# Tensor-engine accumulation extended to 20 slots of the second gathered block, with a second merge from PSUM and swapped sweep banks

A Trainium2 kernel in raw Bass, reviewed for correctness before it was run.

## The reference

~~~python
import math, functools
import jax, jax.numpy as jnp
from jax import lax
import numpy as np
D_MODEL = 1024
BATCH = 1
SEQ = 512
DEPTH = 1
DEC_BATCH = 1
DEC_SEQ = 64
PAST_LEN = 1024
CHUNK = 64
Q_BLOCK = 128
FOX_HEADS = D_MODEL // 128
FOX_DH = 64
DIFF_HEADS = D_MODEL // 256
DIFF_DH = 64
FOX_W = FOX_HEADS * FOX_DH
DIFF_W = DIFF_HEADS * 2 * DIFF_DH
MIX_W = FOX_W + DIFF_W
IN_W = 3 * FOX_W + FOX_HEADS + 3 * DIFF_W
REL_BUCKETS = 32
REL_MAX_DIST = 128
PEER_HEADS = 8
PEER_KEYS = 128
PEER_EXPERTS = PEER_KEYS * PEER_KEYS
PEER_QDIM = 256
PEER_TOPK = 16
PEER_BLOCK = 128
LN_EPS = 1e-5
NEG_INF = -1e30
DEEP_ALPHA = (2 * DEPTH) ** 0.25
DEEP_BETA = (8 * DEPTH) ** -0.25
kernel_name = "hybrid_fox_diffattn_peer_stream_step"
def _layer_norm(x, g, b):
    xf = x.astype(jnp.float32)
    mu = jnp.mean(xf, -1, keepdims=True)
    var = jnp.mean(jnp.square(xf - mu), -1, keepdims=True)
    return ((xf - mu) * lax.rsqrt(var + LN_EPS) * g.astype(jnp.float32) + b.astype(jnp.float32)).astype(x.dtype)
def _rms_norm(x, g):
    xf = x.astype(jnp.float32)
    return (xf * lax.rsqrt(jnp.mean(jnp.square(xf), -1, keepdims=True) + LN_EPS) * g.astype(jnp.float32)).astype(x.dtype)
def _rel_bucket(rel):
    half = REL_BUCKETS // 2
    max_exact = half // 2
    ret = jnp.where(rel > 0, half, 0)
    n = jnp.abs(rel)
    nf = jnp.maximum(n, 1).astype(jnp.float32)
    large = max_exact + (jnp.log(nf / max_exact) / math.log(REL_MAX_DIST / max_exact) * (half - max_exact)).astype(jnp.int32)
    large = jnp.minimum(large, half - 1)
    return ret + jnp.where(n < max_exact, n, large)
def _sweep(block_fn, n_q):
    qblk = min(Q_BLOCK, n_q)
    nblk = n_q // qblk
    out = lax.map(lambda i: block_fn(i * qblk, qblk), jnp.arange(nblk))
    out = jnp.moveaxis(out, 0, 1)
    return out.reshape(out.shape[0], n_q, *out.shape[3:])
def _fox_attend(q, k, v, d_q, d_k, q_off):
    pos_k = jnp.arange(k.shape[1])
    d_qT = jnp.swapaxes(d_q, 1, 2)
    d_kT = jnp.swapaxes(d_k, 1, 2)
    scale = FOX_DH ** -0.5
    def block(s, qblk):
        qb = lax.dynamic_slice_in_dim(q, s, qblk, 1)
        dqb = lax.dynamic_slice_in_dim(d_qT, s, qblk, 2)
        pos_q = q_off + s + jnp.arange(qblk)
        logits = jnp.einsum('bqhd,bkhd->bhqk', qb, k, preferred_element_type=jnp.float32) * scale
        logits = logits + (dqb[..., :, None] - d_kT[..., None, :])
        mask = pos_k[None, :] <= pos_q[:, None]
        p = jax.nn.softmax(jnp.where(mask, logits, NEG_INF), axis=-1)
        return jnp.einsum('bhqk,bkhd->bqhd', p.astype(v.dtype), v)
    return _sweep(block, q.shape[1])
def _diff_attend(q1, q2, k1, k2, v, lam, rel_table, q_off):
    pos_k = jnp.arange(k1.shape[1])
    scale = DIFF_DH ** -0.5
    def block(s, qblk):
        pos_q = q_off + s + jnp.arange(qblk)
        bias = jnp.moveaxis(rel_table[_rel_bucket(pos_k[None, :] - pos_q[:, None])], -1, 0).astype(jnp.float32)
        mask = (pos_k[None, :] // CHUNK) <= (pos_q[:, None] // CHUNK)
        def probs(qx, kx):
            qb = lax.dynamic_slice_in_dim(qx, s, qblk, 1)
            lg = jnp.einsum('bqhd,bkhd->bhqk', qb, kx, preferred_element_type=jnp.float32) * scale + bias
            return jax.nn.softmax(jnp.where(mask, lg, NEG_INF), axis=-1)
        w = probs(q1, k1) - lam * probs(q2, k2)
        return jnp.einsum('bhqk,bkhe->bqhe', w.astype(v.dtype), v)
    return _sweep(block, q1.shape[1])
def _token_mixers(x, past, layer_idx, w_in, b_f, lam_q1, lam_k1, lam_q2, lam_k2, subln_g, w_out, rel_table):
    B, T, _ = x.shape
    h = x @ w_in
    cuts = [FOX_W, 2 * FOX_W, 3 * FOX_W, 3 * FOX_W + FOX_HEADS,
            3 * FOX_W + FOX_HEADS + DIFF_W, 3 * FOX_W + FOX_HEADS + 2 * DIFF_W]
    fq, fk, fv, fg, dq, dk, dv = jnp.split(h, cuts, axis=-1)
    fq = fq.reshape(B, T, FOX_HEADS, FOX_DH)
    fk = fk.reshape(B, T, FOX_HEADS, FOX_DH)
    fv = fv.reshape(B, T, FOX_HEADS, FOX_DH)
    logf = jax.nn.log_sigmoid(fg.astype(jnp.float32) + b_f.astype(jnp.float32))
    dq = dq.reshape(B, T, DIFF_HEADS, 2, DIFF_DH)
    dk = dk.reshape(B, T, DIFF_HEADS, 2 * DIFF_DH)
    dv = dv.reshape(B, T, DIFF_HEADS, 2 * DIFF_DH)
    if past is None:
        fk_all, fv_all, logf_all, dk_all, dv_all = fk, fv, logf, dk, dv
    else:
        c_fk, c_fv, c_lf, c_dk, c_dv = past
        fk_all = jnp.concatenate([c_fk, fk], axis=1)
        fv_all = jnp.concatenate([c_fv, fv], axis=1)
        logf_all = jnp.concatenate([c_lf.astype(jnp.float32), logf], axis=1)
        dk_all = jnp.concatenate([c_dk, dk], axis=1)
        dv_all = jnp.concatenate([c_dv, dv], axis=1)
    P = fk_all.shape[1] - T
    d_cum = jnp.cumsum(logf_all, axis=1)
    fox = _fox_attend(fq, fk_all, fv_all, d_cum[:, P:], d_cum, P)
    lam_init = 0.8 - 0.6 * math.exp(-0.3 * layer_idx)
    lam = (jnp.exp(jnp.sum(lam_q1.astype(jnp.float32) * lam_k1.astype(jnp.float32)))
           - jnp.exp(jnp.sum(lam_q2.astype(jnp.float32) * lam_k2.astype(jnp.float32))) + lam_init)
    dk_all = dk_all.reshape(dk_all.shape[0], dk_all.shape[1], DIFF_HEADS, 2, DIFF_DH)
    diff = _diff_attend(dq[..., 0, :], dq[..., 1, :], dk_all[..., 0, :], dk_all[..., 1, :], dv_all, lam, rel_table, P)
    diff = _rms_norm(diff, subln_g) * (1.0 - lam_init)
    mixed = jnp.concatenate([fox.reshape(B, T, FOX_W), diff.reshape(B, T, DIFF_W)], axis=-1)
    return mixed @ w_out, (fk, fv, logf, dk, dv)
def _peer(x, w_pq, sub_keys, u_tab, v_tab):
    B, T, D = x.shape
    n = B * T
    pad = (-n) % PEER_BLOCK
    xb = jnp.pad(x.reshape(n, D), ((0, pad), (0, 0))).reshape(-1, PEER_BLOCK, D)
    def block(xs):
        q = (xs @ w_pq).reshape(PEER_BLOCK, PEER_HEADS, 2, PEER_QDIM // 2)
        sc = jnp.einsum('thpd,hpnd->thpn', q, sub_keys, preferred_element_type=jnp.float32)
        s, i = lax.top_k(sc, PEER_TOPK)
        cand = (s[:, :, 0, :, None] + s[:, :, 1, None, :]).reshape(PEER_BLOCK, PEER_HEADS, PEER_TOPK * PEER_TOPK)
        cidx = (i[:, :, 0, :, None] * PEER_KEYS + i[:, :, 1, None, :]).reshape(PEER_BLOCK, PEER_HEADS, PEER_TOPK * PEER_TOPK)
        top, sel = lax.top_k(cand, PEER_TOPK)
        eidx = jnp.take_along_axis(cidx, sel, axis=-1)
        g = jax.nn.softmax(top, axis=-1)
        hid = jnp.einsum('td,thkd->thk', xs, u_tab[eidx])
        a = (g * jax.nn.gelu(hid.astype(jnp.float32), approximate=False)).astype(xs.dtype)
        return jnp.einsum('thk,thkd->td', a, v_tab[eidx])
    y = lax.map(block, xb).reshape(-1, D)[:n]
    return y.reshape(B, T, D)
def _trunk(x, past, w_in, b_f, lam_q1, lam_k1, lam_q2, lam_k2, subln_g, w_out, rel_bias,
           ln1_g, ln1_b, ln2_g, ln2_b, peer_wq, peer_subkeys, peer_u, peer_v):
    rows = []
    for l in range(DEPTH):
        past_l = None if past is None else tuple(c[l] for c in past)
        attn, new = _token_mixers(x, past_l, l, w_in[l], b_f[l], lam_q1[l], lam_k1[l], lam_q2[l], lam_k2[l],
                                  subln_g[l], w_out[l], rel_bias)
        x = _layer_norm(DEEP_ALPHA * x + attn, ln1_g[l], ln1_b[l])
        x = _layer_norm(DEEP_ALPHA * x + _peer(x, peer_wq[l], peer_subkeys[l], peer_u[l], peer_v[l]), ln2_g[l], ln2_b[l])
        rows.append(new)
    stacked = [jnp.stack(r, axis=0) for r in zip(*rows)]
    return x, stacked
def setup_inputs(seed: int = 0) -> dict:
    key = jax.random.key(seed)
    ks = jax.random.split(key, 32)
    f32 = jnp.float32
    nrm = lambda k, shape, s=1.0: jax.random.normal(k, shape, f32) * s
    col_scale = jnp.concatenate([
        jnp.ones((2 * FOX_W,), f32), jnp.full((FOX_W,), DEEP_BETA, f32),
        jnp.ones((FOX_HEADS + 2 * DIFF_W,), f32), jnp.full((DIFF_W,), DEEP_BETA, f32)])
    return {
        "x_prompt": nrm(ks[0], (BATCH, SEQ, D_MODEL)),
        "x_sample": nrm(ks[1], (DEC_BATCH, DEC_SEQ, D_MODEL)),
        "cache_fox_k": nrm(ks[2], (DEPTH, DEC_BATCH, PAST_LEN, FOX_HEADS, FOX_DH)),
        "cache_fox_v": nrm(ks[3], (DEPTH, DEC_BATCH, PAST_LEN, FOX_HEADS, FOX_DH), DEEP_BETA),
        "cache_fox_logf": jax.nn.log_sigmoid(jax.random.uniform(ks[4], (DEPTH, DEC_BATCH, PAST_LEN, FOX_HEADS), f32, 1.0, 5.0)),
        "cache_diff_k": nrm(ks[5], (DEPTH, DEC_BATCH, PAST_LEN, DIFF_HEADS, 2 * DIFF_DH)),
        "cache_diff_v": nrm(ks[6], (DEPTH, DEC_BATCH, PAST_LEN, DIFF_HEADS, 2 * DIFF_DH), DEEP_BETA),
        "w_in": nrm(ks[7], (DEPTH, D_MODEL, IN_W), D_MODEL ** -0.5) * col_scale,
        "b_f": jax.random.uniform(ks[8], (DEPTH, FOX_HEADS), f32, 1.0, 4.0),
        "lam_q1": nrm(ks[9], (DEPTH, DIFF_DH), 0.1),
        "lam_k1": nrm(ks[10], (DEPTH, DIFF_DH), 0.1),
        "lam_q2": nrm(ks[11], (DEPTH, DIFF_DH), 0.1),
        "lam_k2": nrm(ks[12], (DEPTH, DIFF_DH), 0.1),
        "subln_g": 1.0 + nrm(ks[13], (DEPTH, 2 * DIFF_DH), 0.02),
        "w_out": nrm(ks[14], (DEPTH, MIX_W, D_MODEL), MIX_W ** -0.5 * DEEP_BETA),
        "rel_bias": nrm(ks[15], (REL_BUCKETS, DIFF_HEADS), 0.5),
        "ln1_g": 1.0 + nrm(ks[16], (DEPTH, D_MODEL), 0.02),
        "ln1_b": nrm(ks[17], (DEPTH, D_MODEL), 0.02),
        "ln2_g": 1.0 + nrm(ks[18], (DEPTH, D_MODEL), 0.02),
        "ln2_b": nrm(ks[19], (DEPTH, D_MODEL), 0.02),
        "peer_wq": nrm(ks[20], (DEPTH, D_MODEL, PEER_HEADS * PEER_QDIM), D_MODEL ** -0.5),
        "peer_subkeys": nrm(ks[21], (DEPTH, PEER_HEADS, 2, PEER_KEYS, PEER_QDIM // 2), (PEER_QDIM // 2) ** -0.5),
        "peer_u": nrm(ks[22], (DEPTH, PEER_EXPERTS, D_MODEL), D_MODEL ** -0.5),
        "peer_v": nrm(ks[23], (DEPTH, PEER_EXPERTS, D_MODEL), DEEP_BETA),
    }
def reference(x_prompt, x_sample, cache_fox_k, cache_fox_v, cache_fox_logf, cache_diff_k, cache_diff_v,
              w_in, b_f, lam_q1, lam_k1, lam_q2, lam_k2, subln_g, w_out, rel_bias,
              ln1_g, ln1_b, ln2_g, ln2_b, peer_wq, peer_subkeys, peer_u, peer_v):
    y_prompt, (p_fk, p_fv, p_lf, p_dk, p_dv) = _trunk(
        x_prompt, None, w_in, b_f, lam_q1, lam_k1, lam_q2, lam_k2, subln_g, w_out, rel_bias,
        ln1_g, ln1_b, ln2_g, ln2_b, peer_wq, peer_subkeys, peer_u, peer_v)
    y_sample, (s_fk, s_fv, s_lf, s_dk, s_dv) = _trunk(
        x_sample, (cache_fox_k, cache_fox_v, cache_fox_logf, cache_diff_k, cache_diff_v),
        w_in, b_f, lam_q1, lam_k1, lam_q2, lam_k2, subln_g, w_out, rel_bias,
        ln1_g, ln1_b, ln2_g, ln2_b, peer_wq, peer_subkeys, peer_u, peer_v)
    return (y_prompt, y_sample, p_fk, p_fv, p_lf, p_dk, p_dv, s_fk, s_fv, s_lf, s_dk, s_dv)
_drawn_inputs = setup_inputs
def setup_inputs(seed=0):
    import zlib
    import numpy as np
    out = dict(_drawn_inputs(seed))
    spreads = {}
    factors = {'cache_fox_logf': 12.473,
     'lam_q1': 3.017,
     'lam_k1': 4.803,
     'subln_g': 2.709,
     'ln2_g': 8.337,
     'ln2_b': 8.215,
     'cache_fox_k': 2.668}
    for name, (base, spread) in spreads.items():
        noise = np.random.default_rng([zlib.crc32(name.encode()), seed]).standard_normal(out[name].shape)
        drawn = base * np.exp(spread * noise) if base else spread * noise
        out[name] = __import__('jax').numpy.asarray(drawn.astype(out[name].dtype))
    for name, factor in factors.items():
        out[name] = (out[name] * factor).astype(out[name].dtype)
    return out
~~~

## The kernel before

This version passed the check below.

Parts that the change does not touch are left out, as marked.

~~~python
from contextlib import ExitStack
import math
import numpy as np
import concourse.bass as bass
from concourse import mybir
ALU = mybir.AluOpType
ACT = mybir.ActivationFunctionType
AX = mybir.AxisListType
F32 = mybir.dt.float32
U32 = mybir.dt.uint32
P = 128
D = 1024
KT = D // P
SEQ, DEC, PAST = 512, 64, 1024
NBP = SEQ // P
NB = NBP + 1
FOX_HEADS, DH = 8, 64
GROUPS = 8
MATS = 2 * GROUPS
SKEYS = PAST + P
QSCALE = DH ** -0.5
MASKED = -1e30 / QSCALE
HEADS, NKEYS, TOPK = 8, 128, 16
HALVES = 2 * HEADS
CAND = TOPK * TOPK
SLOTS = HEADS * TOPK
NEG_MAX = -3.0e38
EPS = 1e-5
ALPHA = 2.0 ** 0.25
LAM_INIT = 0.8 - 0.6 * math.exp(-0.3 * 0)
BUCKETS, MAX_DIST = 32, 128
REACH = PAST + P
FLEN = REACH + SEQ
TPL = 2 * SEQ - P
PROMPT_PART = (REACH - (SEQ - P) - (P - 1), TPL + P - 1, P)
NEAR = PAST - MAX_DIST
SAMPLE_PART = (NEAR + P - (DEC - 1), MAX_DIST + DEC + DEC - 1, DEC)
SETUP_ROWS = 4
FCH = FLEN // SETUP_ROWS
SMP = NBP
LAST = NB - 1
WRING = 5
HELD = 3
X_STEPS, O_STEPS, W_STEPS = 13, 14, HEADS + 2
# ... lines 45 to 66 left out
PART_BASE = [sum(len(parts_of(q)) for q in range(p)) for p in range(NB + 1)]
GATHERED = (0, 3, SMP)
DENSE = (1, 2)
def part_at(p, at):
    if p == SMP:
        return PART_BASE[NB]
    return PART_BASE[p] + 1 + next(n for n, (_, h1) in enumerate(parts_of(p)) if at < h1 * TOPK)
PART_STARTS = {(p, h0 * TOPK) for p in range(NB) for h0, _ in parts_of(p)}
URING, VRING = 6, 6
GRP = 4
MARKS = 16
DRING = 8
LAST_Q = len(GATHERED) - 1
JSLOTS = NBP * SLOTS + DEC
U_LAG, H_LAG = 3, 2
D_LAG = U_LAG + H_LAG + GRP - 1
V_LAG = D_LAG + 3
V_AT = V_LAG - U_LAG
J_STEPS = JSLOTS + V_LAG
def part_of(k):
    return min(k // SLOTS, NBP)
def end_of(p):
    return min((p + 1) * SLOTS, JSLOTS)
def has_row(k):
    return part_of(k) in GATHERED
def row_no(k):
    return k if k < SLOTS else k - len(DENSE) * SLOTS
def on_tensor(k):
    return part_of(k) == 0 and k >= 3 and (62 <= k < 122 or k % 3 != 2)
ROWS = [k for k in range(JSLOTS) if has_row(k)]
PE_COUNT, DV_COUNT = [0], [0]
for _k in range(JSLOTS):
    PE_COUNT.append(PE_COUNT[-1] + (has_row(_k) and on_tensor(_k)))
    DV_COUNT.append(DV_COUNT[-1] + (has_row(_k) and not on_tensor(_k)))
def ring_plan(jobs, size):
    plan, had, last = {}, [0] * size, [None] * size
    for n, k in enumerate(jobs):
        b = n % size
        plan[k] = (b, last[b], had[b])
        last[b], had[b] = k, had[b] + 1
    return plan
def buffer_plan():
    plan, free_at, last, had = {}, [0] * (URING + VRING), [None] * (URING + VRING), [0] * (URING + VRING)
    for j in range(JSLOTS + V_AT):
        jobs = [("u", j, range(URING) if has_row(j) else range(URING + VRING), U_LAG)] if j < JSLOTS else []
        if j >= V_AT and has_row(j - V_AT):
            jobs.append(("v", j - V_AT, range(URING, URING + VRING), V_LAG))
        for table, k, allowed, lag in jobs:
            b = min(allowed, key=lambda n: (free_at[n], n))
            plan[table, k] = (b, last[b], had[b])
            last[b], had[b], free_at[b] = (table, k), had[b] + 1, k + lag + 1
    return plan
BUFFERS = buffer_plan()
D_PLAN = ring_plan(range(PE_COUNT[JSLOTS]), DRING)
# ... lines 121 to 131 left out
BAND = 32
BIAS_ROW = SEQ + P - 1
T_ROUNDS = [mats(p) * len(rounds_of(p)) for p in range(NB)]
STAGES = {
# ... lines 136 to 140 left out
SWEEP_FROM, SWEEP, SWEEP_TO = NBP * SLOTS - SLOTS + 7.0, 412.0, JSLOTS - 2.0
# ... lines 142 to 144 left out
MID_OF = {k: p for p in range(1, SMP) for k in mid_slots(p)}
T_BASE = [sum(T_ROUNDS[:p]) for p in range(NB + 1)]
DBLK = len(DENSE) * P
HOMES = 64
CHUNKS = ((0, 54), (54, 91), (91, P))
WIDEST = max(hi - lo for lo, hi in CHUNKS)
TOK = 4
GROUPS_D = DBLK // TOK
DRING_T = 6
HOTS = 3
G_LAG, OUT_LAG = 2, 3
ROWS_AT = 56
# ... lines 157 to 169 left out
USERS = sweep_users()
G_USERS = [u for u in USERS if u[0] == "g"]
G_INDEX = {u: n for n, u in enumerate(G_USERS)}
BANKED = [u for u in USERS if u[0] in ("t", "g", "r")]
BANK_AT = {u: n for n, u in enumerate(BANKED)}
CHUNK_OF = [next(c for c, (lo, hi) in enumerate(CHUNKS) if lo <= n < hi) for n in range(P)]
FEW = BANK_AT["g", 1, 0]
def bank_plan():
    plan, last = [], [None] * 4
    for m in range(len(BANKED)):
        bank = m % 2 if m < FEW else (m - FEW + 2) % 4
        plan.append((bank, last[bank]))
        last[bank] = m
    return plan
BANK_PLAN = bank_plan()
D_STEPS = len(USERS) + OUT_LAG
def home_pieces(c):
    lo, hi = CHUNKS[c]
    out = []
    while lo < hi:
        n = min(hi - lo, HOMES - lo % HOMES)
        out.append((lo, lo % HOMES, n))
        lo += n
    return out
def sweep_marks():
    before = USERS.index(("v", 0, 0))
    out = [SWEEP_FROM + (k + 0.5) * (SWEEP - SWEEP_FROM) / before for k in range(before)]
    cost = [{"v": 3.5, "g": 1.0, "r": 1.0}[u[0]] for u in USERS[before:]] + [1.0] * OUT_LAG
    at, total = 0.0, sum(cost)
    for c in cost:
        out.append(SWEEP + (at + 0.5 * c) * (SWEEP_TO - SWEEP) / total)
        at += c
    return out
def spans():
    out = [("j", 0, J_STEPS, 0.0, float(J_STEPS))]
    for p in range(NB):
        if p == 0:
            x, a, o, w, t = (-100.0, -72.0), (-79.2, -45.0), (-45.0, -30.0), (-30.0, -20.0), (-27.3, 40.0)
            out.append(("h", 0, H_STEPS, -58.5, -46.0))
        else:
            x, a, o, w, t = np.array(STAGES[p]).astype(float)
            if p < SMP:
                out.append(("c", p, 1, x[1], x[1] + 1.0))
        out += [("x", p, X_STEPS) + tuple(x), ("a", p, a_steps(p)) + tuple(a), ("o", p, O_STEPS if p else O0_STEPS) + tuple(o),
                ("w", p, W_STEPS) + tuple(w), ("t", p, len(t_plan(p))) + tuple(t)]
    for q, p in enumerate(GATHERED):
        end = float(end_of(p) + V_LAG)
        if q == 0:
            out.append(("m", q, 1, end + 1.0, end + 2.0))
        out.append(("f", q, 1, end + 1.2, end + 2.2))
        rows = 510.0 if q == 0 else end + 4.0
        out.append(("n", q, 2, rows, rows + 3.0))
    for n, p in enumerate(DENSE):
        out.append(("b", n, 2, end_of(p) + U_LAG + 0.4, end_of(p) + U_LAG + 3.4))
    out.append(("d", 0, D_STEPS, 0.0, 0.0))
    out.append(("e", 0, 4, JSLOTS + 3.0, JSLOTS + 8.0))
    return out
def weave(lanes):
    marks = []
    for name, p, steps, lo, hi in spans():
        marks += [(m, name, p) for m in (t0_marks() if (name, p) == ("t", 0) else sweep_marks() if name == "d" else
                                         [lo + (k + 0.5) * (hi - lo) / steps for k in range(steps)])]
    live = {}
    for _, name, p in sorted(marks):
        if name in lanes:
            if (name, p) not in live:
                live[name, p] = lanes[name](p)
            next(live[name, p])
    for lane in live.values():
        assert next(lane, None) is None
EARLY = 14
EARLY_AT = {("wo", 4): 6, ("wo", 5): 1, ("wo", 6): 1, ("wo", 7): 1, ("wq", 0): 1, ("wq", 1): 1, ("wq", 2): 1, ("wq", 3): 1, ("wq", 4): 1}
def x_tiles(p):
# ... lines 243 to 249 left out
STREAM = [(p,) + t for p in range(NB) for t in x_tiles(p) + y_tiles(p)]
WHERE = {t: n for n, t in enumerate(STREAM)}
def build(nc, a, o, scr):
    with ExitStack() as ctx:
        def sb(name, shape, dt=F32):
            return ctx.enter_context(nc.sbuf_tensor(name, shape, dt))
        def sem(name):
            return ctx.enter_context(nc.semaphore(name))
# ... lines 258 to 291 left out
        NK = PAST + DEC
# ... lines 293 to 333 left out
        best_i = sb("best_i", [P, HEADS, TOPK], U32)
        pick = sb("pick", [P, 2, SLOTS], U32)
        rowid = work
        row_d = [sb(f"row_d{n}", [P, 2, SLOTS]) for n in range(len(DENSE))]
        g_d = [sb(f"g_d{n}", [P, SLOTS]) for n in range(len(DENSE))]
        hid_d = [sb(f"hid_d{n}", [P, SLOTS]) for n in range(len(DENSE))]
        g_next = sb("g_next", [P, SLOTS])
        idx = [sb(f"idx{n}", [P, SLOTS], U32) for n in range(2)] * 2 + [sb("idx2", [P, SLOTS], U32)]
        g = [sb(f"g{n}", [P, SLOTS]) for n in range(2)]
        neg_max = sb("neg_max", [P, MATS])
        row_sum = sb("row_sum", [P, MATS])
# ... lines 345 to 348 left out
        rstd = sb("rstd", [P, 2])
        stats2 = sb("stats2", [P, 2, 2, 6])
        mv2 = sb("mv2", [P, 2, 2])
        statd = sb("statd", [P, 2, 2, 6])
        mvd_all = sb("mvd", [P, 2, 2])
        mvd = [mvd_all[:, n, :] for n in range(2)]
        rstdd = sb("rstdd", [P, 2])
        rstd2 = sb("rstd2", [P, 2, 2])
        ms4 = sb("ms4", [P, 3, 4])
        eps = sb("eps", [P, 1])
        hid = sb("hid", [P, MARKS])
        act_h = sb("act_h", [P, MARKS])
        coef = sb("coef", [P, MARKS])
        gbias = sb("gbias", [FOX_HEADS, 1])
        logf = sb("logf", [FOX_HEADS, 2, P])
        d_cum = sb("d_cum", [FOX_HEADS, P])
        carry = sb("carry", [FOX_HEADS, 1])
        lam_s = sb("lam_s", [P, 8])
        acc = ctx.enter_context(nc.psum_tensor("acc", [P, D], F32))
        mixer = ctx.enter_context(nc.psum_tensor("mixer", [P, 6 * 512], F32))
        ps_s, ps_o2, ps_t = mixer[:, 0:3 * 512], mixer[:, 3 * 512:5 * 512], mixer[:, 5 * 512:]
        ps_o = ps_o2.rearrange("p (a n) -> p a n", n=512)
        x_mid = mixer[:, D:2 * D]
        acc_p = [acc[:, 0:512], acc[:, 512:D]]
        banks = [acc[:, 0:512], acc[:, 512:D], ps_s[:, D:D + 512], ps_t[:, :]]
        acc_d = [[ps_s[:, 0:512], ps_s[:, 512:D]], [ps_o[:, 0, :], ps_o[:, 1, :]]]
        acc_d2 = [ps_s[:, 0:D], ps_o2]
        s_const = sem("s_const")
        s_subln = sem("s_subln")
        s_subk = sem("s_subk")
        s_rel = sem("s_rel")
        s_far = sem("s_far")
        s_made = sem("s_made")
        s_lamin = sem("s_lamin")
        s_zero = sem("s_zero")
        s_pad = sem("s_pad")
        s_row = sem("s_row")
        s_rowc = sem("s_rowc")
        s_rone = sem("s_rone")
        s_rout = sem("s_rout")
        s_tin = sem("s_tin")
        s_tmask = sem("s_tmask")
        s_smask = sem("s_smask")
        s_sout = sem("s_sout")
        s_lam = sem("s_lam")
        s_lame = sem("s_lame")
        early_in = [sem(f"early_in{n}") for n in range(EARLY)]
        xT_in = sem("xT_in")
        sbias_in = [sem(f"sbias_in{n}") for n in range(2)]
# ... lines 398 to 480 left out
        dve_link = sem("dve_link")
        def wait(eng, semaphore, value):
            if value > 0:
                eng.wait_ge(semaphore, value)
# ... lines 485 to 509 left out
        def row_added(eng, k):
            if on_tensor(k):
                eng.wait_ge(vP_used, PE_COUNT[k + 1])
            else:
                eng.wait_ge(vD_used, DV_COUNT[k + 1])
        def keys_gone(eng):
            eng.wait_ge(o_done, MATS * SMP)
# ... lines 517 to 533 left out
        def x_sync(sp, p):
            wait(sp, wo_done, KT * p)
            sp.dma_start(xT[:, :, :].rearrange("p c q -> p (c q)"), a["xT"][p * P:(p + 1) * P, :]).then_inc(xT_in, 16)
            if p == SMP:
# ... lines 538 to 600 left out
        def sweep_loads(sp):
            for n in range(P):
# ... lines 603 to 609 left out
                else:
                    sp.wait_ge(qh_done, HALVES * NB)
                    sp.wait_ge(sc_done, HEADS * NB)
                sp.dma_start(tiles[b], a["peer_v"][n * P:(n + 1) * P, :]).then_inc(tile_in[b], 16)
        def norm_row(pe, row, banks):
            for hf, bank in enumerate(banks):
                last = pe.matmul(bank, ident[64:96, 64 + row:65 + row].broadcast_to([32, P]),
# ... lines 617 to 624 left out
        def bias_rows(pe, rows):
            pe.wait_ge(s_rel, 32)
            pe.wait_ge(s_far, 1)
            for c in rows:
                wait(pe, s_rowc, c - 1)
                pe.matmul(ps_s[0:4, c % 2 * 512:c % 2 * 512 + FCH], relb, onehot_r[:, c * FCH:(c + 1) * FCH], start=True, stop=True)\
                    .then_inc(s_row, 1)
        def x_tensor(pe, p):
            frames = DEC if p == SMP else P
            pe.wait_ge(xT_in, 16 * (p + 1))
            wait(pe, qh_out, HEADS * p)
            wait(pe, t_out, T_BASE[p])
            for t in range(MATS):
                if t == (1 if p == 0 else 0):
# ... lines 639 to 673 left out
        def ready(pe, p):
# ... lines 675 to 677 left out
            if p == 0:
                pe.wait_ge(s_pad, 1)
                pe.wait_ge(s_made, 6)
                pe.wait_ge(ln_in, 16)
            wait(pe, sc_out, HEADS * p)
        def a_tensor(pe, p):
            nk, tb = nkeys(p), T_BASE[p]
# ... lines 685 to 697 left out
            def transposes(m):
                if not 0 <= m < MATS:
                    return
                pe.wait_ge(exp_done, MATS * p + m + 1)
                wait(pe, t_out, tb + m)
                for j in range(nk // P):
                    last = pe.transpose(turned(p, m)[:, j * P:(j + 1) * P], logit_p[m % 3][:, j * P:(j + 1) * P], ident[:, :])
                last.then_inc(t_done, 1)
            def attend(m):
                if not 0 <= m < MATS:
                    return
                pe.wait_ge(t_out, tb + m + 1)
                if m == 0:
                    pe.wait_ge(v_out, 2 * (p + 1))
# ... lines 712 to 726 left out
        def sample_tensor(pe, p):
# ... lines 728 to 745 left out
            def transposes(g_, r):
# ... lines 747 to 750 left out
                c0, n = rounds[r]
                wait(pe, t_out, tb + nr * g_ + r - 1)
                for j in range(n):
                    at = (c0 + j) * P
# ... lines 755 to 758 left out
            def attend(g_):
                if not 0 <= g_ < GROUPS:
                    return
                pe.wait_ge(t_out, tb + nr * (g_ + 1))
                if g_ == 0:
                    pe.wait_ge(v_out, 2 * (p + 1))
# ... lines 765 to 799 left out
        def o0_tensor(pe):
# ... lines 801 to 815 left out
            for hf in range(2):
# ... lines 817 to 821 left out
                if hf == 0:
                    last.then_inc(wo_half, 1)
            wide_row(pe, 1, 1, ps_s[:, D:D + 512]).then_inc(ln1_row, 1)
            keep_warm(pe, 2)
            yield
# ... lines 827 to 839 left out
        def o_tensor(pe, p):
# ... lines 841 to 855 left out
            for c in range(KT):
                wo_tile(pe, p, c, mixT, [ps_o[:, hf, :] for hf in range(2)])
                if c == 3:
                    yield
            norm_row(pe, 0, [ps_s[:, 0:512], ps_s[:, 512:D]]).then_inc(ln1_row, 1)
            for _ in range(4):
                yield
# ... lines 863 to 867 left out
            for c in range(KT):
                last = pe.transpose(ps_s[:, c * P:(c + 1) * P], x1[p][:, c * P:(c + 1) * P], ident[:, :])
            last.then_inc(x1T_done, 1)
            yield
            yield
        def w_tensor(pe, p):
            def key_scores(h):
# ... lines 875 to 877 left out
                for j in range(2):
                    last = pe.matmul(ps_s[:, h % 2 * 512 + j * P:h % 2 * 512 + (j + 1) * P], qh[h % 2][:, j * P:(j + 1) * P],
                                     sub_k[:, 2 * h + j, :], start=True, stop=True)
                last.then_inc(sc_done, 1)
            if p == 0:
                pe.wait_ge(s_subk, 16)
            pe.wait_ge(x1T_out, p + 1)
            for t in range(W_STEPS):
                if t < HEADS:
                    if t >= 2:
                        pe.wait_ge(qh_out, HEADS * p + t - 1)
                    for j in range(2):
                        if (p, t, j) == (0, 1, 1):
                            key_scores(0)
                        w = landed(pe, p, "wq", 2 * t + j).rearrange("p (c n) -> p c n", n=P)
                        for c in range(KT):
                            last = pe.matmul(ps_o[:, t % 2, j * P:(j + 1) * P], w[:, c, :], mixT[:, c, :],
                                             start=c == 0, stop=c == KT - 1)
                        last.then_inc(qh_done, 1)
                if 0 <= t - 1 < HEADS and (p, t) != (0, 1):
                    key_scores(t - 1)
                yield
        def j_tensor(pe, _):
            for j in range(J_STEPS):
                v = j - V_LAG
                if v >= 0 and has_row(v) and on_tensor(v):
                    n = PE_COUNT[v]
                    pe.wait_ge(diag_done, n + 1)
                    b, _, nth = BUFFERS["v", v]
                    pe.wait_ge(rows_in[b], 16 * (nth + 1))
                    for hf in range(2):
                        last = pe.matmul(acc_p[hf], diags[D_PLAN[n][0]],
                                         row_buf[b][:, hf * 512:(hf + 1) * 512], start=n == 0, stop=n + 1 == PE_COUNT[JSLOTS])
                    last.then_inc(vP_used, 1)
                yield
        def f_tensor(pe, q):
            if q == LAST_Q:
                pe.wait_ge(vD_used, DV_COUNT[JSLOTS])
                pe.wait_ge(bank_out, len(BANKED))
                for hf in range(2):
                    last = pe.matmul(acc_p[hf], ident2[:, :], y_rows[q][:, hf * 512:(hf + 1) * 512], start=True, stop=True)
                last.then_inc(joined, 1)
            yield
        def sweep_tensor(pe, _):
            def bank_free(u):
                b, before = BANK_PLAN[BANK_AT[u]]
                if before is not None:
                    pe.wait_ge(bank_out, before + 1)
                elif b < 2:
                    pe.wait_ge(acc_read, 1)
                return banks[b]
            def turn(u):
                if u[1] == 0:
                    pe.wait_ge(max_done, a_end(SMP))
                pe.wait_ge(a_made, u[1] + 1)
                bank = bank_free(u)
                for c, src in enumerate((row_d[u[1]][:, 0, :], row_d[u[1]][:, 1, :], hid_d[u[1]][:, :])):
                    last = pe.transpose(bank[:, c * P:(c + 1) * P], src, ident[:, :])
                last.then_inc(bank_done, 1)
            def shares(u):
                g_, w = G_INDEX[u], CHUNKS[u[1]][1] - CHUNKS[u[1]][0]
                pe.wait_ge(hot_done, g_ + 1)
                bank = bank_free(u)
                for t in range(TOK):
                    last = pe.matmul(bank[:, t * w:(t + 1) * w], hot_j[g_ % HOTS][:, t * P:(t + 1) * P],
                                     hot_i[g_ % HOTS][:, t * w:(t + 1) * w], start=True, stop=True)
                last.then_inc(bank_done, 1)
            def rows(u):
                bank = bank_free(u)
                pe.matmul(bank, ident[64:96, 64 + u[1]:65 + u[1]].broadcast_to([32, P]),
                          d_neg[64:96, u[2] * 512:(u[2] + 1) * 512], start=True, stop=True).then_inc(bank_done, 1)
            def residual():
                pe.wait_ge(sc_out, HEADS * NB)
                pe.wait_ge(qh_out, HEADS * NB)
                pe.wait_ge(t_out, T_BASE[NB])
                for q, p in enumerate(DENSE):
                    for hf in range(2):
                        pe.matmul(acc_d[q][hf], ident_a[:, :], x1[p][:, hf * 512:(hf + 1) * 512], start=True, stop=False)
            def spread(n):
# ... lines 957 to 977 left out
        def x_scalar(act, p):
            frames = DEC if p == SMP else P
            for t in range(X_STEPS):
# ... lines 981 to 986 left out
                if t in (2, 4):
                    q = t // 2 - 1
                    act.wait_ge(qk_done, MATS * p + 4 * q + 4)
                    if q == 0:
                        wait(act, s_done, MATS * p)
                        if p == 0:
                            act.wait_ge(s_pad, 1)
# ... lines 994 to 1006 left out
        def mixed_free(act, p):
            if p == 3:
                act.wait_ge(u_used, SLOTS)
                act.wait_ge(acc_made, 1)
        def a_scalar(act, p):
            nk, tb = nkeys(p), T_BASE[p]
# ... lines 1013 to 1020 left out
            def move_pT(m):
# ... lines 1022 to 1025 left out
                act.wait_ge(t_done, tb + m + 1)
                nc.scalar.copy(pT2[m % 2][:, 0:nk // P, :], turned(p, m)[:, 0:nk].rearrange("p (c q) -> p c q", q=P)).then_inc(t_out, 1)
            def output(m):
                if not (0 <= m < MATS and on_scalar(m)):
# ... lines 1030 to 1043 left out
        def sample_scalar(act, p):
# ... lines 1045 to 1054 left out
            def move_pT(g_, r):
# ... lines 1056 to 1062 left out
                nc.scalar.copy(pT_s[g_ % 2][0:keys, c0:c0 + n, :],
                               turned(p, nr * g_ + r)[0:keys, 0:n * P].rearrange("p (c q) -> p c q", q=P)).then_inc(t_out, 1)
            def output(g_):
                if not 0 <= g_ < GROUPS:
# ... lines 1067 to 1086 left out
        def h_scalar(act, _):
            for t in range(H_STEPS):
                if t == 1:
                    act.wait_ge(mixF_done, 1)
                    nc.scalar.copy(mixT0[:, 0:4, :], ps_s[:, D:D + 512].rearrange("p (c q) -> p c q", q=P)).then_inc(mixF_out, 1)
                yield
        def o0_scalar(act):
            for t in range(O0_STEPS):
# ... lines 1095 to 1097 left out
                if t == 2:
                    act.wait_ge(mixT_done, 1)
                    nc.scalar.copy(mixT0[:, 4:KT, :], ps_s[:, 0:512].rearrange("p (c q) -> p c q", q=P)).then_inc(mixT_out, 1)
                    act.wait_ge(ln1_row, 1)
                    for hf in range(2):
# ... lines 1103 to 1115 left out
        def o_scalar(act, p):
            frames = DEC if p == SMP else P
            for t in range(O_STEPS):
# ... lines 1119 to 1132 left out
                if t == 13:
                    act.wait_ge(x1T_done, p + 1)
                    act.wait_ge(wo_done, KT * (p + 1))
                    nc.scalar.copy(mixT[:, :, :], ps_s[:, 0:D].rearrange("p (c q) -> p c q", q=P)).then_inc(x1T_out, 1)
                yield
        def w_scalar(act, p):
# ... lines 1139 to 1144 left out
            def score(h):
                if 0 <= h < HEADS:
                    act.wait_ge(sc_done, HEADS * p + h + 1)
                    if h == 0:
                        wait(act, pick_done, PART_BASE[p])
                    r, at = slice(0, P), h
                    if p == SMP:
                        r, at = slice(h // 4 * DEC, (h // 4 + 1) * DEC), h % 4
                    nc.scalar.copy(sc_flat[r, at * 2 * P:(at + 1) * 2 * P], ps_s[r, h % 2 * 512:h % 2 * 512 + 2 * P]).then_inc(sc_out, 1)
            for t in range(W_STEPS):
                if (p, t) == (0, 2):
# ... lines 1156 to 1168 left out
        def j_scalar(act, _):
            for j in range(J_STEPS):
                k = j - U_LAG - H_LAG
                if 0 <= k < JSLOTS and has_row(k) and k % GRP == GRP - 1:
# ... lines 1173 to 1181 left out
                    if s >= MARKS:
                        used = ROWS[s + GRP - 1 - MARKS] + 1
                        wait(act, diag_done, PE_COUNT[used])
                        wait(act, vD_used, DV_COUNT[used])
                    act.wait_ge(gelu_done, nth + 1)
                    for i in range(GRP):
# ... lines 1188 to 1192 left out
                if 0 <= v < JSLOTS and has_row(v):
                    p = part_of(v)
                    q = GATHERED.index(p)
                    if v == p * SLOTS:
# ... lines 1197 to 1199 left out
                        elif q == 1:
                            act.wait_ge(x1_done, NB)
                            act.wait_ge(sc_done, HEADS * NB)
                        else:
                            act.wait_ge(spread_done, 1)
                        if p == SMP:
                            nc.scalar.mul(y_rows[q][0:DEC, :], x1[p][0:DEC, :], ALPHA)
                            nc.scalar.mul(y_rows[q][DEC:P, :], x1[p][DEC:P, :], 0.0).then_inc(acc_made, 1)
                        else:
                            nc.scalar.mul(y_rows[q], x1[p][:, :], ALPHA).then_inc(acc_made, 1)
                    if on_tensor(v):
                        n = PE_COUNT[v]
                        b, before, _ = D_PLAN[n]
                        if before is not None:
                            act.wait_ge(vP_used, before + 1)
                        nc.scalar.activation(diags[b], ident[:, :], ACT.Copy,
                                             scale=coef[:, row_no(v) % MARKS:row_no(v) % MARKS + 1]).then_inc(diag_done, 1)
                yield
        def b_scalar(act, n):
            act.wait_ge(u_used, end_of(DENSE[n]))
            nc.scalar.activation(hid_d[n][:, :], hid_d[n][:, :], ACT.Gelu).then_inc(gelu_d, 1)
            yield
# ... lines 1222 to 1234 left out
        def sweep_scalar(act, _):
            def shares_out(u, bank):
                lo, hi = CHUNKS[u[1]]
                if u[1:] == (0, 0):
                    act.wait_ge(out_k, 16 * NB)
                    act.wait_ge(out_v, 16 * NB)
                    act.wait_ge(o_done, a_end(SMP))
                    act.wait_ge(wo_done, KT * NB)
                    act.wait_ge(sc_done, HEADS * NB)
                if u[2] == 0:
                    wait(act, spread_done, hi - HOMES)
                part = bank[:, 0:TOK * (hi - lo)].rearrange("p (t i) -> p i t", t=TOK)
                for i, home, n in home_pieces(u[1]):
# ... lines 1248 to 1250 left out
            for s in range(D_STEPS):
                if s >= OUT_LAG and USERS[s - OUT_LAG] in BANK_AT:
# ... lines 1253 to 1259 left out
                    else:
                        if u[1:] == (2, 0):
                            act.wait_ge(pick_done, PART_BASE[NB])
                        at = (u[1] - 2) * D + u[2] * 512
                        last = nc.scalar.copy(ln2_rows[:, at:at + 512], bank)
# ... lines 1265 to 1273 left out
        def x_vector(dve, p, chain):
# ... lines 1275 to 1277 left out
            for t in range(X_STEPS):
                if t == 1:
                    dve.wait_ge(gate_done, p + 1)
                    wait(dve, qh_done, HALVES * p)
                    if p >= 2:
                        dve.wait_ge(out_lf[p % 2], 16 * (p // 2))
# ... lines 1284 to 1303 left out
                if t == 9:
# ... lines 1305 to 1315 left out
                    else:
                        wait(dve, s_done, MATS * p)
                        link(nc.vector.tensor_tensor_scan(d_cum[:, :], lf_row, lf_row, carry[:, 0:1], ALU.add, ALU.bypass))
                        link(nc.vector.tensor_copy(carry[:, :], d_cum[:, P - 1:P]))
# ... lines 1320 to 1330 left out
        def a_vector(dve, p, chain):
            nk, tb, link = nkeys(p), T_BASE[p], chain.link
            mixed = x1[p]
            def logits(m):
# ... lines 1335 to 1338 left out
                if m == 0:
                    wait(dve, sc_done, HEADS * p)
                    if p == 0:
                        dve.wait_ge(s_tmask, 2)
# ... lines 1343 to 1572 left out
        def j_vector(dve, _):
            for j in range(J_STEPS):
                k = j - U_LAG
                if 0 <= k < JSLOTS:
                    p = part_of(k)
                    if k == p * SLOTS:
                        dve.wait_ge(x1_done, p + 1)
                    if has_row(k):
                        s = row_no(k)
                        if s % GRP == 0 and s >= MARKS:
                            dve.wait_ge(gelu_done, (s - MARKS) // GRP + 1)
                        h = hid[:, s % MARKS:s % MARKS + 1]
                    else:
                        h = hid_d[DENSE.index(p)][:, k - p * SLOTS:k - p * SLOTS + 1]
                    b, _, nth = BUFFERS["u", k]
                    dve.wait_ge(rows_in[b], 16 * (nth + 1))
                    u, x = row_buf[b], x1[p][:, :]
                    if k in MID_OF:
                        dve.wait_ge(x_placed, MID_OF[k])
                        x = x_mid
                    nc.vector.tensor_tensor_reduce(out=u, in0=u, in1=x, scale=1.0, scalar=0.0, op0=ALU.mult,
                                                   op1=ALU.add, accum_out=h).then_inc(u_used, 1)
                v = j - V_LAG
                if v >= 0 and has_row(v) and not on_tensor(v):
                    p, n = part_of(v), DV_COUNT[v]
                    q, c = GATHERED.index(p), row_no(v) % MARKS
                    dve.wait_ge(coef_done, row_no(v) // GRP + 1)
                    if n == DV_COUNT[p * SLOTS]:
                        dve.wait_ge(acc_made, q + 1)
                    else:
                        dve.wait_ge(vD_used, n)
                    b, _, nth = BUFFERS["v", v]
                    dve.wait_ge(rows_in[b], 16 * (nth + 1))
                    nc.vector.scalar_tensor_tensor(y_rows[q], row_buf[b], coef[:, c:c + 1], y_rows[q], ALU.mult, ALU.add)\
                        .then_inc(vD_used, 1)
                yield
        def b_vector(dve, n):
            yield
            dve.wait_ge(gelu_d, n + 1)
            dve.wait_ge(pick_done, PART_BASE[DENSE[n]] + 1)
            nc.vector.tensor_tensor(hid_d[n][:, :], hid_d[n][:, :], g_d[n][:, :], ALU.mult).then_inc(a_made, 1)
            yield
        def f_vector(dve, q, chain):
            link, y, n = chain.link, y_rows[q], q % 2
            wait(dve, vD_used, DV_COUNT[end_of(GATHERED[q])])
            if q == LAST_Q:
                dve.wait_ge(joined, 1)
                y = acc
            elif q == 0:
                dve.wait_ge(acc_read, 1)
            for hf in range(2):
                last = nc.vector.bn_stats(stats2[:, n, hf, :], y[:, hf * 512:(hf + 1) * 512])
            link(last)
            nc.vector.bn_aggr(mv2[:, n, :], stats2[:, n, :, :].rearrange("p a n -> p (a n)")).then_inc(ln2_v, 1)
            yield
        def m_vector(dve, q):
            dve.wait_ge(vP_used, PE_COUNT[end_of(0)])
            wait(dve, vD_used, DV_COUNT[end_of(0)])
            dve.wait_ge(acc_made, 1)
            nc.vector.tensor_tensor(y_rows[q], y_rows[q], acc[:, :], ALU.add).then_inc(acc_read, 1)
            yield
        def rows_made(dve):
            dve.wait_ge(bank_out, BANK_AT["r", 3, 1] + 1)
        def n_vector(dve, q, chain):
            link, y, n = chain.link, y_rows[q], q % 2
            dve.wait_ge(ln2_r, q + 1)
            link(nc.vector.reciprocal(rstd2[:, n, 1:2], rstd2[:, n, 0:1]))
            link(nc.vector.tensor_scalar(y[:, :], (acc if q == LAST_Q else y)[:, :], mv2[:, n, 0:1], rstd2[:, n, 1:2],
                                         ALU.subtract, ALU.mult))
            yield
            rows_made(dve)
            link(nc.vector.tensor_tensor(y[:, :], y[:, :], ln2_rows[:, 0:D], ALU.mult))
            nc.vector.tensor_tensor(y[:, :], y[:, :], ln2_rows[:, D:2 * D], ALU.add).then_inc(y_done, 1)
            yield
        def sweep_vector(dve, _, chain):
            link = chain.link
            def hots(u):
                g_ = G_INDEX[u]
                lo, hi = CHUNKS[u[1]]
                w, t0 = hi - lo, u[2] * TOK
                if u[1:] == (0, 0):
                    dve.wait_ge(bank_out, BANK_AT["t", len(DENSE) - 1, 0] + 1)
                    dve.wait_ge(qh_done, HALVES * NB)
                if g_ >= HOTS:
                    dve.wait_ge(bank_done, BANK_AT[G_USERS[g_ - HOTS]] + 1)
# ... lines 1658 to 1664 left out
            for s in range(D_STEPS):
                if s < len(USERS) and USERS[s][0] == "g":
                    hots(USERS[s])
                yield
# ... lines 1669 to 1706 left out
        def _(sp):
# ... lines 1708 to 1719 left out
            for q, p in enumerate(DENSE):
                sp.wait_ge(yd_done, q + 1)
                sp.dma_start(o["y"][p * P:(p + 1) * P, :], y_dense[q]).then_inc(out_yd, 16)
            sp.wait_ge(out_k, 16 * NB)
            sp.wait_ge(out_v, 16 * NB)
            for n in range(2):
                sp.wait_ge(out_lf[n], 16 * ((NB + 1 - n) // 2))
                sp.wait_ge(out_y[n], 16 * ((len(GATHERED) + 1 - n) // 2))
            sp.wait_ge(out_yd, 16 * len(DENSE))
        @block.gpsimd
        def _(pool):
# ... lines 1731 to 1753 left out
            for n, r in enumerate((0, DEC)):
                wait(pool, s_smask, n)
                part = smask_tile[r:r + DEC, PAST:PAST + DEC]
                nc.gpsimd.affine_select(out=part, in_=part, compare_op=ALU.is_ge, fill=MASKED, base=0,
                                        pattern=[[-1, DEC]], channel_multiplier=1).then_inc(s_smask, 1)
            pool.wait_ge(s_smask, 2)
            pool.wait_ge(s_rone, 16)
            def copies(first, n, copies_, name, h, signal):
                dst = bass.AP(scr[name].tensor, h * copies_ * (n + 1), [[n + 1, copies_], [1, n]])
                src = bass.AP(scr["row"].tensor, h * FLEN + first, [[0, copies_], [1, n]])
# ... lines 1764 to 1834 left out
def kernel(**inputs):
# ... lines 1836 to 1873 left out
    ins = {k: nc.dram_tensor(f"in_{k}", v.shape, mybir.dt.from_np(v.dtype), kind="ExternalInput").ap()
           for k, v in arrays.items()}
    o = {k: nc.dram_tensor(f"out_{k}", s, F32, kind="ExternalOutput").ap() for k, s in outs.items()}
    scr = {k: nc.dram_tensor(f"scr_{k}", s, F32, kind="Internal").ap()
# ... lines 1878 to 1890 left out
~~~

## The change

The gathered value rows of block 0 are already summed partly on the tensor engine in `acc` and merged once into `y_rows[0]`. This change also sends the first 20 slots of block 3 (slots 384 to 403) through diagonal matmuls into `acc`, and merges them into `y_rows[1]` with a second `m` step. This takes work off the vector engine. Because `acc` is now busy longer, the sweep's early transposes and shares use `ps_s[:, D:D + 512]` and `ps_t` first, and take `acc` only after both merges.

~~~diff
--- before.py
+++ after.py
@@ -90,10 +90,13 @@
 def has_row(k):
     return part_of(k) in GATHERED
 def row_no(k):
     return k if k < SLOTS else k - len(DENSE) * SLOTS
+MERGE = (SLOTS, NBP * SLOTS - SLOTS + 20)
 def on_tensor(k):
-    return part_of(k) == 0 and k >= 3 and (62 <= k < 122 or k % 3 != 2)
+    if part_of(k) == 0:
+        return k >= 3 and (62 <= k < 122 or k % 3 != 2)
+    return MERGE[1] - 20 <= k < MERGE[1]
 ROWS = [k for k in range(JSLOTS) if has_row(k)]
 PE_COUNT, DV_COUNT = [0], [0]
 for _k in range(JSLOTS):
     PE_COUNT.append(PE_COUNT[-1] + (has_row(_k) and on_tensor(_k)))
@@ -213,10 +216,10 @@
         out += [("x", p, X_STEPS) + tuple(x), ("a", p, a_steps(p)) + tuple(a), ("o", p, O_STEPS if p else O0_STEPS) + tuple(o),
                 ("w", p, W_STEPS) + tuple(w), ("t", p, len(t_plan(p))) + tuple(t)]
     for q, p in enumerate(GATHERED):
         end = float(end_of(p) + V_LAG)
-        if q == 0:
-            out.append(("m", q, 1, end + 1.0, end + 2.0))
+        if q < LAST_Q:
+            out.append(("m", q, 1, MERGE[q] + V_LAG + 1.0, MERGE[q] + V_LAG + 2.0))
         out.append(("f", q, 1, end + 1.2, end + 2.2))
         rows = 510.0 if q == 0 else end + 4.0
         out.append(("n", q, 2, rows, rows + 3.0))
     for n, p in enumerate(DENSE):
@@ -369,9 +372,9 @@
         ps_s, ps_o2, ps_t = mixer[:, 0:3 * 512], mixer[:, 3 * 512:5 * 512], mixer[:, 5 * 512:]
         ps_o = ps_o2.rearrange("p (a n) -> p a n", n=512)
         x_mid = mixer[:, D:2 * D]
         acc_p = [acc[:, 0:512], acc[:, 512:D]]
-        banks = [acc[:, 0:512], acc[:, 512:D], ps_s[:, D:D + 512], ps_t[:, :]]
+        banks = [ps_s[:, D:D + 512], ps_t[:, :], acc[:, 0:512], acc[:, 512:D]]
         acc_d = [[ps_s[:, 0:512], ps_s[:, 512:D]], [ps_o[:, 0, :], ps_o[:, 1, :]]]
         acc_d2 = [ps_s[:, 0:D], ps_o2]
         s_const = sem("s_const")
         s_subln = sem("s_subln")
@@ -900,15 +903,18 @@
         def j_tensor(pe, _):
             for j in range(J_STEPS):
                 v = j - V_LAG
                 if v >= 0 and has_row(v) and on_tensor(v):
-                    n = PE_COUNT[v]
+                    n, q = PE_COUNT[v], GATHERED.index(part_of(v))
+                    first = n == PE_COUNT[part_of(v) * SLOTS]
+                    if first:
+                        wait(pe, acc_read, q)
                     pe.wait_ge(diag_done, n + 1)
                     b, _, nth = BUFFERS["v", v]
                     pe.wait_ge(rows_in[b], 16 * (nth + 1))
                     for hf in range(2):
                         last = pe.matmul(acc_p[hf], diags[D_PLAN[n][0]],
-                                         row_buf[b][:, hf * 512:(hf + 1) * 512], start=n == 0, stop=n + 1 == PE_COUNT[JSLOTS])
+                                         row_buf[b][:, hf * 512:(hf + 1) * 512], start=first, stop=n + 1 == PE_COUNT[MERGE[q]])
                     last.then_inc(vP_used, 1)
                 yield
         def f_tensor(pe, q):
             if q == LAST_Q:
@@ -922,14 +928,15 @@
             def bank_free(u):
                 b, before = BANK_PLAN[BANK_AT[u]]
                 if before is not None:
                     pe.wait_ge(bank_out, before + 1)
-                elif b < 2:
-                    pe.wait_ge(acc_read, 1)
+                elif b >= 2:
+                    pe.wait_ge(acc_read, LAST_Q)
                 return banks[b]
             def turn(u):
                 if u[1] == 0:
                     pe.wait_ge(max_done, a_end(SMP))
+                    pe.wait_ge(t_out, T_BASE[NB])
                 pe.wait_ge(a_made, u[1] + 1)
                 bank = bank_free(u)
                 for c, src in enumerate((row_d[u[1]][:, 0, :], row_d[u[1]][:, 1, :], hid_d[u[1]][:, :])):
                     last = pe.transpose(bank[:, c * P:(c + 1) * P], src, ident[:, :])
@@ -1600,8 +1607,10 @@
                     if n == DV_COUNT[p * SLOTS]:
                         dve.wait_ge(acc_made, q + 1)
                     else:
                         dve.wait_ge(vD_used, n)
+                    if q == 1:
+                        dve.wait_ge(acc_read, 2)
                     b, _, nth = BUFFERS["v", v]
                     dve.wait_ge(rows_in[b], 16 * (nth + 1))
                     nc.vector.scalar_tensor_tensor(y_rows[q], row_buf[b], coef[:, c:c + 1], y_rows[q], ALU.mult, ALU.add)\
                         .then_inc(vD_used, 1)
@@ -1617,19 +1626,19 @@
             wait(dve, vD_used, DV_COUNT[end_of(GATHERED[q])])
             if q == LAST_Q:
                 dve.wait_ge(joined, 1)
                 y = acc
-            elif q == 0:
-                dve.wait_ge(acc_read, 1)
+            else:
+                dve.wait_ge(acc_read, q + 1)
             for hf in range(2):
                 last = nc.vector.bn_stats(stats2[:, n, hf, :], y[:, hf * 512:(hf + 1) * 512])
             link(last)
             nc.vector.bn_aggr(mv2[:, n, :], stats2[:, n, :, :].rearrange("p a n -> p (a n)")).then_inc(ln2_v, 1)
             yield
         def m_vector(dve, q):
-            dve.wait_ge(vP_used, PE_COUNT[end_of(0)])
-            wait(dve, vD_used, DV_COUNT[end_of(0)])
-            dve.wait_ge(acc_made, 1)
+            dve.wait_ge(vP_used, PE_COUNT[MERGE[q]])
+            wait(dve, vD_used, DV_COUNT[MERGE[q]])
+            dve.wait_ge(acc_made, q + 1)
             nc.vector.tensor_tensor(y_rows[q], y_rows[q], acc[:, :], ALU.add).then_inc(acc_read, 1)
             yield
         def rows_made(dve):
             dve.wait_ge(bank_out, BANK_AT["r", 3, 1] + 1)
~~~

## The check

The check is the build for the chip, then a run in the instruction-level simulator with its race detector on. The run must end, and the outputs must be finite and agree with the reference within bounds. The ways it can end:

A. it passes
B. a data race: two accesses to the same memory (SBUF, PSUM or DRAM) that nothing orders, a PSUM bank conflict among them
C. a semaphore race: a wait that different increments can meet, or an increment or clear that is not ordered with a wait and can change what the wait sees
D. deadlock or hang: instructions wait on each other for ever, whether the build finds the cycle, the simulator stops, or the run times out
E. NaN or inf turns up in an output or on the way
F. wrong values: finite, but they differ from the reference by more than the check allows
G. a read of memory that was never written or still holds another tile's data, or an access out of bounds
H. the build refuses the kernel: no space, an operand or instruction that the hardware rules do not allow, or a check of the builder such as low-precision accumulation
I. the chip stops the program with an error

## The review, before the run

**Constants.** JSLOTS = 576, J_STEPS = 587 and V_LAG = 3+2+4-1+3 = 11. `MERGE` = (128, 404). `on_tensor` adds slots 384..403, all in part 3, so q = 1. PE_COUNT is 104 at 128 and at 384, and 124 at 404 and at the end. DV_COUNT is 24 at 128, at 384 and at 404.

**Least trusted: `acc_read` on the vector engine.**
- `acc_read` is raised only by `m_vector`, once for q = 0 and once for q = 1. The value 2 therefore needs the second `m_vector` instruction, which is `nc.vector.tensor_tensor(y_rows[q], y_rows[q], acc[:, :], ALU.add)` on the vector queue.
- `j_vector` now says `if q == 1: dve.wait_ge(acc_read, 2)` before each vector-side row of part 3. The first such row is v = 404, because `MERGE[1] - 20 <= k < MERGE[1]` ends at 403. It is emitted at j = 404 + 11 = 415.
- `weave` sorts marks. The `j` span gives step k the mark k + 0.5, so this wait has mark 415.5.
- The `m` span for q = 1 runs from `MERGE[q] + V_LAG + 1.0` = 416 to 417 in one step, so its mark is 416.5.
- Step j = 416 also has mark 416.5. The tuple order puts "j" before "m", so v = 405 also precedes the merge.
- The vector engine executes its stream in order. It stops at v = 404 waiting for `acc_read` = 2, and the only instruction that can raise it from 1 to 2 stands later in the same stream. No other engine increments `acc_read`, so the wait never ends.
- The q = 0 merge escapes. Its last vector row is at most v = 127 (j = 138), the merge mark is 140.5, and the row path has no `acc_read` wait for q = 0. Slots after 127 are dense until 384.

**What then stalls.** PE can emit the last block 3 matmul (v = 403, mark 414.5), so `vP_used` can reach 124. The merge that would consume it is unreachable. PE's later `pe.wait_ge(acc_read, LAST_Q)` for `acc`, `f_vector` and the outputs all stay blocked.

**Accumulation group, safe.** `first` is true at n = 0 and n = 104. `stop` falls at n = 103 and n = 123. The second group waits `acc_read` >= 1 before overwriting `acc`, so the first merge has read it. The start flag clears the bank's `has_written` bits, as the PSUM page of the Trainium skill describes, and no other group is open in `acc` then.

**Merge waits, safe in themselves.** `m_vector(1)` needs `vP_used` 124, `vD_used` 24 and `acc_made` 2, none of which depends on a later vector row.

**Diagonal ring, safe.** `D_PLAN` is rebuilt for 124 jobs, and the scalar engine waits `vP_used` before reusing a diagonal. Coefficient reuse waits `diag_done` and `vD_used` counts that follow `on_tensor`.

**Row buffers, safe.** `row_added` chooses `vP_used` or `vD_used` through the same `on_tensor`.

**Sweep banks, probably safe.** Users before `FEW` now alternate on `ps_s[:, D:D + 512]` and `ps_t`. `turn` waits `max_done` at `a_end(SMP)` and now `t_out` at `T_BASE[NB]`, which covers the logits and the turned probabilities. The visible later code uses only `ps_s[:, 0:D]` and `ps_o`. Part of the mixer code is not shown, which leaves a small chance of a race.

**First `acc` use by the sweep, probably safe.** User `("g", 1, 0)` waits `acc_read` >= 2. Chunk 1's copy-out needs `spread_done` >= 27, so this user should come well after mark 414.5 and PE would not block its own matmuls. The user order is not shown.

**Numerics and shapes, safe.** The same fp32 sum is split differently, and `acc` and `y_rows` are both [128, 1024].

A fix is to place the q = 1 merge between the marks of j = 414 and j = 415 on the vector lane, or to drop the wait from rows that precede the merge and rely on a chained order.

A 3%, B 3%, C 1%, D 90%, E 0.5%, F 1%, G 0.5%, H 0.5%, I 0.5%.

Forecast: D.

## The result

The version deadlocked.

~~~text
DeadlockException: Deadlock detected!
simulate(): machine quiescent with 5 timeline(s) still parked — deadlock:
  core 0 I-11837: parked on SemWait { wait: SyncWait { sync_type: semaphore, id: 222, ant_name: Some("u_used"), wait_mode: sem_ge_imm, wait_value: Some(416), wait_reg: None }, receive_overhead_ns: 4 }
  core 0 I-15842: parked on SemWait { wait: SyncWait { sync_type: semaphore, id: 230, ant_name: Some("acc_read"), wait_mode: sem_ge_imm, wait_value: Some(2), wait_reg: None }, receive_overhead_ns: 11 }
  core 0 I-3232: parked on SemWait { wait: SyncWait { sync_type: semaphore, id: 227, ant_name: Some("vD_used"), wait_mode: sem_ge_imm, wait_value: Some(25), wait_reg: None }, receive_overhead_ns: 8 }
  core 0 I-657: parked on SemWait { wait: SyncWait { sync_type: semaphore, id: 212, ant_name: Some("spread_done"), wait_mode: sem_ge_imm, wait_value: Some(29), wait_reg: None }, receive_overhead_ns: 0 }
  core 0 I-8720: parked on SemWait { wait: SyncWait { sync_type: semaphore, id: 213, ant_name: Some("hot_done"), wait_mode: sem_ge_imm, wait_value: Some(65), wait_reg: None }, receive_overhead_ns: 12 }
  Core 0: DVE waits for an instruction of its own.
  Core 0: DVE is stuck at I-15842 (EventSemaphore, just before kernel.py:1615): acc_read (Sem230) is 1 and must be >= 2. DVE I-15854 (TensorTensor, kernel.py:1641) would add 1, but comes 8 instructions after this wait, on the same engine.
  Core 0: PL is stuck at I-3232 (RegisterMove, just before kernel.py:1712): vD_used (Sem227) is 24 and must be >= 25. DVE I-15843 (TensorScalarPtr, kernel.py:1615) would add 1, but comes 1 instruction after I-15842, where DVE is stuck; 171 more instructions would add to it.
  Core 0: PE is stuck at I-8720 (EventSemaphore, just before kernel.py:949): hot_done (Sem213) is 64 and must be >= 65. DVE I-16051 (TensorScalarPtr, kernel.py:1671) would add 1, but comes 156 instructions after I-15842, where DVE is stuck; 127 more instructions would add to it.
  Core 0: SP is stuck at I-657 (DMACopy, kernel.py:616): spread_done (Sem212) is 28 and must be >= 29. PE I-8736 (Matmult, kernel.py:969) would add 1, but comes 14 instructions after I-8720, where PE is stuck; 99 more instructions would add to it.
  Core 0: ACT is stuck at I-11837 (EventSemaphore, just before kernel.py:1186): u_used (Sem222) is 413 and must be >= 416. DVE I-18455 (ISA, kernel.py:1600) would add 1, but comes 3 instructions after I-15842, where DVE is stuck; 162 more instructions would add to it.
~~~

## The repair

A later version passed the same check. Against the failing version:

~~~diff
--- before.py
+++ after.py
@@ -212,19 +212,20 @@
         else:
             x, a, o, w, t = np.array(STAGES[p]).astype(float)
             if p < SMP:
                 out.append(("c", p, 1, x[1], x[1] + 1.0))
         out += [("x", p, X_STEPS) + tuple(x), ("a", p, a_steps(p)) + tuple(a), ("o", p, O_STEPS if p else O0_STEPS) + tuple(o),
                 ("w", p, W_STEPS) + tuple(w), ("t", p, len(t_plan(p))) + tuple(t)]
     for q, p in enumerate(GATHERED):
         end = float(end_of(p) + V_LAG)
         if q < LAST_Q:
-            out.append(("m", q, 1, MERGE[q] + V_LAG + 1.0, MERGE[q] + V_LAG + 2.0))
+            merge = MERGE[q] + V_LAG + (1.0 if q == 0 else -0.3)
+            out.append(("m", q, 1, merge, merge + 1.0))
         out.append(("f", q, 1, end + 1.2, end + 2.2))
         rows = 510.0 if q == 0 else end + 4.0
         out.append(("n", q, 2, rows, rows + 3.0))
     for n, p in enumerate(DENSE):
         out.append(("b", n, 2, end_of(p) + U_LAG + 0.4, end_of(p) + U_LAG + 3.4))
     out.append(("d", 0, D_STEPS, 0.0, 0.0))
     out.append(("e", 0, 4, JSLOTS + 3.0, JSLOTS + 8.0))
     return out
 def weave(lanes):
~~~

## Why

**The lines.** The change added a wait to the vector-side rows of the second gathered part:

`if q == 1:`
`    dve.wait_ge(acc_read, 2)`

It placed the second merge with `MERGE[q] + V_LAG + 1.0, MERGE[q] + V_LAG + 2.0`. The only increment of `acc_read` is in `m_vector`, once for q = 0 and once for q = 1, on the vector engine itself.

**Code order on the vector engine.** `MERGE[1]` is 404 and `V_LAG` is 11. The `j` lane gives step j the mark j + 0.5.
- Step j = 414 (v = 403, the last tensor row of part 3) has mark 414.5.
- Step j = 415 (v = 404, the first vector row of part 3) has mark 415.5. It carries the wait.
- The q = 1 merge has one step from 416 to 417, so its mark is 416.5. Step j = 416 (v = 405) has the same mark and sorts first, because "j" precedes "m".

The waiter is therefore earlier in the vector stream and the holder is later. The wait for `acc_read` >= 2 holds the stream back from the merge that would raise it from 1 to 2.

**The message agrees with the count.**
- The tool says DVE waits for an instruction of its own, with `acc_read` at 1 and the adding TensorTensor 8 instructions later.
- `u_used` is 413. Step 415 issues the dot product of k = 412 before its row, which makes 413.
- `vD_used` is 24, which is `DV_COUNT[404]`. One instruction plus 171 more would add to it: 108 rows from 404 to 511 and 64 from 512 to 575, which is 172.

**The other four engines follow.** PL waits for `vD_used` 25, which the row of v = 404 would give. ACT waits for `u_used` 416. PE waits for `hot_done` 65, raised by a later vector instruction. SP waits for `spread_done` 29, raised by PE behind its own stop. None of these is a second cycle.

**The repair.** One value decides: `merge = MERGE[q] + V_LAG + (1.0 if q == 0 else -0.3)`. For q = 1 the span becomes 414.7 to 415.7 and the mark 415.2. The merge now stands after step 414 and before step 415. On PE, the mark order puts the matmuls of v = 403 at 414.5. The merge's own waits (`vP_used` 124, `vD_used` 24, `acc_made` 2) need no later vector row.

The following `out.append(("m", q, 1, merge, merge + 1.0))` only carries the new value. The q = 0 branch keeps its old mark of 140.5 and has nothing to do with the fault.

This cures the fault rather than silencing it. The wait stays, and it now orders the merge's write of `y_rows[1]` before the row that reads and rewrites it. Deleting the wait and leaving the merge at 416.5 would remove this self-wait (not run). It would leave rows 404 and 405 ahead of a merge whose wait on `vD_used` asks for no more than 24, so their updates of `y_rows[1]` would not be covered by its wait.

**Not settled.** The message does not print `vP_used`, so it does not give that count directly. The fault does not depend on that. The swapped banks, the new `t_out` wait and the second accumulation group stand unchanged in the passing version.

## On a chip

It would hang on a chip too. The Trainium skill's PSUM page says the VectorE queue is strict FIFO, and its page on debugging hangs names unsatisfiable semaphore waits as a cause. By the code, the only increment that could satisfy this wait stands behind it in the same queue.

## The review in hindsight

The review was right, in cause and in letter. The deciding step was to list who raises `acc_read`, then turn `weave`'s marks into numbers: v = 404 at 415.5 and the merge at 416.5, with the tie at 416.5 settled by "j" sorting before "m". The run confirms the exact trip through `u_used` at 413 and `vD_used` at 24.

There is one imprecise sentence and one real flaw, both small. It said that PE's `pe.wait_ge(acc_read, LAST_Q)` would stay blocked. With `acc_read` at 1 that wait could not have been met, but the stop that the run shows for PE is at `hot_done`, which `shares` waits for before it calls `bank_free`, because the vector engine also makes the hots.

Its second suggested fix, to "drop the wait from rows that precede the merge and rely on a chained order", does not say which chain, and the merge's waits give none. Its wait on `vD_used` asks for `DV_COUNT[MERGE[q]]`, which is 24, and rows 404 and 405 would raise the count to 25 and 26. That merge wait would have to rise as well (not run). Its first fix is the one that later passed.

## What to carry to other kernels

When a change adds a wait on a semaphore, list every instruction that raises it and the engine each one runs on. If the needed increment is on the waiter's own in-order engine, it must come earlier in that stream, so compute both positions in the final schedule, ties included. When lanes are placed by marks, an offset that was harmless for one instance can put a second instance behind the wait it must serve.
